# A change to a kernel

A Trainium2 kernel in raw Bass. Each change is traced through the code before it is run; then its result is given, and at the end why.

## The inputs

From the reference program:

~~~python
D_MODEL = 1024
BATCH = 1
SEQ = 256
DEPTH = 2
GRID_W = 64
CTX_LEN = 256
N_MIXERS = 2
N_HEADS = 16
HEAD_DIM = D_MODEL // N_HEADS
NA_KH = 8
NA_KW = 16
SWA_KV_HEADS = 4
SWA_GROUP = N_HEADS // SWA_KV_HEADS
SWA_WINDOW = 128
SWA_BLOCK = 128
D_FF = 4 * D_MODEL
ROPE_BASE = 10000.0
NORM_EPS = 1e-6
NEG_INF = -1e30
N_NA_LAYERS = (DEPTH + 1) // 2
N_SWA_LAYERS = DEPTH // 2
CHUNK = 64
Q_BLOCK = 128
N_A_LAYERS = DEPTH // 2
N_B_LAYERS = DEPTH - N_A_LAYERS
SSM_GROUP = 16
N_GROUPS = D_MODEL // SSM_GROUP
SSM_STATE = 64
HEAD_DIM_2 = 64
N_HEADS_2 = D_MODEL // HEAD_DIM_2
D_FF_2 = 2816
CONV_W = 3
EPS = 1e-6
DT_MIN = 1e-3
DT_MAX = 1e-1
_drawn_inputs = setup_inputs
def setup_inputs(seed=0):
    out = dict(first_inputs(seed))
    for name, value in second_inputs(seed + 1).items():
        if name != "x":
            out[name + "_2"] = value
    return out
def setup_inputs(seed=0):
    import zlib
    import numpy as np
    out = dict(_drawn_inputs(seed))
    spreads = {}
    factors = {'g_mix': 8.0,
     'g_mlp': 3.649,
     'na_q_gain': 8.0,
     'na_k_gain': 8.0,
     'na_rpb': 8.0,
     'swa_q_gain': 8.0,
     'swa_k_gain': 8.0,
     'swa_sink': 8.0,
     'a_norm_2': 7.7,
     'a_lam_re_2': 8.0,
     'a_b_re_2': 2.789,
     'a_b_im_2': 2.826,
     'a_c_re_2': 2.765,
     'a_c_im_2': 2.716,
     'kv_norm_2': 5.629,
     'k_norm_2': 8.0,
     'b_norm_2': 8.0,
     'b_q_norm_2': 8.0,
     'ffn_norm_2': 3.197,
     'ffn_conv_b_2': 4.74}
    for name, (base, spread) in spreads.items():
        noise = np.random.default_rng([zlib.crc32(name.encode()), seed]).standard_normal(out[name].shape)
        drawn = base * np.exp(spread * noise) if base else spread * noise
        out[name] = __import__('jax').numpy.asarray(drawn.astype(out[name].dtype))
    for name, factor in factors.items():
        out[name] = (out[name] * factor).astype(out[name].dtype)
    return out
~~~

## The kernel

This version passes the check below. Parts that the changes do not touch are left out, as marked.

~~~python
from contextlib import ExitStack, contextmanager
import numpy as np
import concourse.bass as bass
from concourse import mybir
ALU = mybir.AluOpType
ACT = mybir.ActivationFunctionType
AX = mybir.AxisListType
F32 = mybir.dt.float32
F32R = mybir.dt.float32r
P = 128
D = 1024
KT = D // P
SEQ = 256
TOK = 2 * SEQ
HEADS = 16
# ... lines 16 to 19 left out
FT = DFF2 // P
GRID_W = 64
UNIT = 1024
VW = 256
RING = 4
CREDIT = RING
# ... lines 26 to 33 left out
CH = 8
NCH = SEQ // CH
PAIRS = GROUPS // 2
QJ = 8
NQ = PAIRS // QJ
QH = QJ // 2
POW = CH + 1
N_ADA = 48
# ... lines 42 to 48 left out
def increments(s):
# ... lines 50 to 65 left out
    elif s.kind == "UP":
        c.update(g1=n // 2, a1=n // 2, conv=n // 2, d1=n // 2, a2=n // 2, d2=n // 2, a3=n // 2, f_lo=n // 2)
# ... lines 68 to 73 left out
    if s.ada:
        c.update(ada_read=sum(s.ada), mod=sum(s.ada) // 4)
    return c
def make_plan():
    stages = [
        Stage("ada_first", "ADA", 0),
        Stage("qk0", "QK", 16, tok=TOK, ada=(0, 1) * 8),
        Stage("v0", "V", 8, tok=TOK, ada=(1, 1, 1, 2, 2, 2, 1, 0)),
        Stage("wo0", "RES", 8, tok=TOK, ada=(1,) * 6 + (0, 0), norm=True, gate=(0, 2)),
        Stage("up0a", "MLP", HALF, tok=TOK, ada=(0, 1, 1, 1) * 4),
        Stage("down0a", "RES", 8, units=2, tok=TOK, ada=(1,) * 16, gate=(0, 5)),
        Stage("up0b", "MLP", HALF, tok=TOK, ada=(1, 2, 2, 2) * 4),
        Stage("down0b", "RES", 8, units=2, tok=TOK, norm=True, gate=(0, 5)),
        Stage("q1", "QK", 8),
        Stage("k1", "QK", 2, tok=TOK),
        Stage("v1", "V", 2, tok=TOK),
        Stage("wo1", "RES", 8, norm=True, gate=(1, 2)),
        Stage("up1a", "MLP", HALF),
        Stage("down1a", "RES", 8, units=2, gate=(1, 5)),
        Stage("up1b", "MLP", HALF),
        Stage("down1b", "RES", 8, units=2, norm=True, gate=(1, 5), prep=(("a", 0),)),
        Stage("win", "IN", 8, late="a"),
        Stage("glu", "GLU", 16, prep=(("ffn0", SEQ),)),
        Stage("fup0", "UP", 2 * FT, late="ffn0"),
        Stage("fdown0", "RES", 8, units=3, norm=True, prep=(("kv", 0), ("b", SEQ))),
# ... lines 99 to 101 left out
        Stage("wo2", "RES", 8, norm=True, prep=(("ffn1", SEQ),)),
        Stage("fup1", "UP", 2 * FT, late="ffn1"),
        Stage("fdown1", "RES", 8, units=3),
    ]
    total = {}
    tile0 = unit0 = 0
    for s in stages:
        s.base = dict(total)
        s.tile0, s.unit0 = tile0, unit0
        inc = increments(s)
        if s.name == "ada_first":
            inc = {"ada_read": FIRST_ADA, "mod": 4, "sq": KT}
        for k, v in inc.items():
            total[k] = total.get(k, 0) + v
        tile0 += s.tiles
# ... lines 117 to 120 left out
for _name, _n in [("gqk0", 16), ("gqk1", 10), ("gqk2", 16), ("g_mix", 32), ("g_mlp", 32), ("a_norm", 8), ("kv_norm", 8),
                  ("b_norm", 8), ("ffn_norm", 16), ("a_d", 8), ("conv_w", 2 * 3 * FT), ("conv_b", 2 * FT),
# ... lines 123 to 134 left out
def program(nc, weights, ada_w, ada_b, x_t, vecs, cons, bias_na, ssm_in, ssm_bc, scratch, out):
# ... lines 136 to 139 left out
    with ctx:
        base = (nc.sbuf_base + 63) // 64 * 64
        cursor = [base]
        def place(name, shape, dt=F32, at=None):
            size = int(np.prod(shape[1:])) * 4
            off = cursor[0] if at is None else at
            if at is None:
                cursor[0] += (size + 31) // 32 * 32
            return nc.alloc_sbuf_tensor_at(name, shape, dt, offset=off)
        raw = place("raw", [P, RING, UNIT])
        split_at = cursor[0]
        w_hi = place("w_hi", [P, RING, UNIT], F32R)
        w_lo = place("w_lo", [P, RING, UNIT], F32R)
        ada_at = cursor[0]
        ada_raw = place("ada_raw", [P, 2, UNIT])
        silu_row = place("silu_row", [P, 2, UNIT])
        h = place("h", [P, KT, TOK])
# ... lines 157 to 164 stand in the diff
        mod = place("mod", [P, 2, N_ADA, 2])
        gain = place("gain", [P, 2, 2, KT, 2])
        silu = place("silu", [P, KT, 2])
        silu_pad = place("silu_pad", [P, KT, 32])
        ada_sb = place("ada_sb", [P, P])
        ada_acc = place("ada_acc", [P, 2, 4, 2])
        zeros = place("zeros", [P, P])
        sq_at = cursor[0]
        sq = place("sq", [P, 2, TOK])
        rs = place("rs", [P, 2, TOK])
        rsn_at = cursor[0]
        rsn = place("rsn", [P, TOK])
        ssum = place("ssum", [P, TOK])
        tmp = place("tmp", [P, 2, TOK])
        ROOT2 = (ssum, rsn)
        half_eps = place("half_eps", [P, 1])
        whole_eps = place("whole_eps", [P, 1])
        hid_hi = place("hid_hi", [P, HALF, TOK], F32R, at=big)
        hid_lo = place("hid_lo", [P, HALF, TOK], F32R, at=big + 32768)
        ada_first = [[place(f"ada_first{n}{c}", [P, UNIT], at=at + c * 4096) for c in range(4)] for n, at in enumerate((big, big + 16384))]
        ada_first.append([place(f"ada_first2{c}", [P, UNIT], at=u_at + 8192 + c // 2 * 16384 + c % 2 * 4096) for c in range(4)])
        ada_first.append(ada_first[0])
        qk0 = place("qk0", [P, 16, TOK], at=big)
        val0 = place("val0", [P, 4, D], at=big + 32768)
        q1 = place("q1", [P, 8, SEQ], at=big)
        k1 = place("k1", [P, 2, TOK], at=big + 8192)
        turned = place("turned", [P, 10, SEQ], at=big + 16384)
        val1 = place("val1", [P, 4, 256], at=big + 32768)
        k2 = place("k2", [P, 8, SEQ], at=big)
        q2 = place("q2", [P, 8, SEQ], at=big + 8192)
        val2 = place("val2", [P, 2, D], at=big + 32768)
        at_ = big + 49152
        prob = place("prob", [P, 4, TOK], at=at_)
        prob_t = place("prob_t", [P, 4, TOK], at=at_ + 8192)
        late_y2 = place("late_y2", [P, 2, SEQ], at=big + 43008)
        col_v = place("col_v", [P, 4], at=rsn_at + 1024)
        col_y = place("col_y", [P, 4], at=rsn_at + 1056)
        stat = place("stat", [P, 4, 4, 2], at=rsn_at)
        neg_sink = place("neg_sink", [P, HEADS], at=rsn_at + 256)
        bias_sb = place("bias_sb", [P, 4, 2, SEQ], at=sq_at)
        sb_r = place("sb_r", [P, 3, 2, 384], at=big + 16384)
        sb_e = place("sb_e", [P, 2, 2, 384], at=big + 25600)
        sb_n = place("sb_n", [P, 2, 2, 384], at=at_)
# ... lines 208 to 215 stand in the diff
        f_h = place("f_h", [P, 2, SEQ], at=fx + 4096)
        f_g = place("f_g", [P, 2, SEQ], at=fx + 6144)
        pw = place("pw", [P, 3, 2, POW, PAIRS], at=big + 32768)
        bbar = place("bbar", [P, 2, PAIRS, SSM_H], at=big + 40960)
        b_in = place("b_in", [P, 2, PAIRS, SSM_H], at=big + 45056)
        rot0 = place("rot0", [P, 3, PAIRS, NCH], at=big + 49152)
        sv = place("sv", [P, 24, PAIRS], at=big + 61440)
        assert 3 * 2 * POW * PAIRS * 4 <= 8192
# ... lines 224 to 232 left out
        HOME0 = table_home("0", u_at, (sq_at + 4096, sq_at + 12288), PAIRS // 2)
        HOME1 = table_home("1", big + 32768, (big + 32768 + 25600, big + 32768 + 30208), PAIRS // 2)
        hid1_hi = place("hid1_hi", [P, HALF, SEQ], F32R, at=big)
        hid1_lo = place("hid1_lo", [P, HALF, SEQ], F32R, at=big + 16384)
# ... lines 237 to 239 left out
        s_bat = place("s_bat", [P, 2, QJ, 2, P], at=big + 32768)
        s_bat2 = place("s_bat2", [P, QJ, 2, P], at=big + 57344)
        BAT_TAB = [s_bat[:, 0], s_bat[:, 1], s_bat2[:, :], s_bat[:, 0]]
        s_ca = place("s_ca", [P, 2, QJ, 2, P], at=big + 16384)
        s_toep = place("s_toep", [P, 2, 2 * QJ, P], at=big)
        s_ca2 = place("s_ca2", [P, 2, QJ, 2, P], at=u_at)
        s_toep2 = place("s_toep2", [P, 2, 2 * QJ, P], at=u_at + 16384)
        CA_TAB = [s_ca[:, 0], s_ca[:, 1], s_ca2[:, 0], s_ca2[:, 1]]
        TOEP_TAB = [s_toep[:, 0], s_toep[:, 1], s_toep2[:, 0], s_toep2[:, 1]]
        u_sc = place("u_sc", [P, 2, CH, 4, NCH], at=big + 49152)
# ... lines 250 to 257 left out
        h_high = place("h_high", [P, 2, 2, QJ, NCH], at=big + 32768 + 8192)
        H_ST = [h_low[:, 0], h_low[:, 1], h_high[:, 0], h_high[:, 1]]
        y_t = place("y_t", [P, 2, CH, 8, SSM_H], at=big + 57344)
        y2 = place("y2", [P, 4, 4, 4, NCH], at=big + 16384)
        ge_z = place("ge_z", [P, 4, 4, 4, NCH], at=big + 24576)
        ge_s = place("ge_s", [P, 4, 4, 4, NCH], at=big)
        bank_pair = [ctx.enter_context(nc.psum_tensor(f"bank{i}", [P, 2, 512], F32)) for i in range(4)]
        psum = [bank_pair[i // 2][:, i % 2, :] for i in range(8)]
        TILE, SS, SS2, ADA_BANK = psum[0:4], psum[4], psum[5], psum[6]
# ... lines 267 to 271 left out
        def VC(name, i, n=1):
            return vec[:, bass.ds(VEC[name][0] + i, n)]
        def sem(name):
            return ctx.enter_context(nc.semaphore(name))
        raw_in = [sem(f"raw_in{i}") for i in range(RING)]
# ... lines 277 to 280 left out
        S = {
            "hi": sem("unit_hi"),
# ... lines 283 to 285 left out
            "mod": sem("mod_done"),
# ... lines 287 to 291 left out
            "f_lo": sem("dve_hidden_lo"),
# ... lines 293 to 339 left out
            def link(self, ins):
                self.until(self.mark(ins))
# ... lines 342 to 364 left out
        def table_events(s, u):
            lag = 1 if s.tok == TOK else 2
# ... lines 367 to 382 left out
                yield from range(n)
            else:
                with repeat(eng, n, chain, per) as i:
                    yield i
        NORM_TOK = {"mix0": TOK, "mlp0": TOK, "mix1": TOK}
        NORM_COLS = {n: slice(SEQ, TOK) for n in ("q2", "fup0", "fup1")}
        LATE = {s.name: s.more["late"] for s in ST.values() if s.more.get("late")}
        PREPARED = {"win": ("down1b", 1, 0), "k2": ("fdown0", 2, 0), "q2": ("fdown0", 2, 1),
                    "fup0": ("glu", 1, 0), "fup1": ("wo2", 1, 0)}
# ... lines 392 to 397 stand in the diff
        HANDOVER = {"v0": (("qk0", ("a1", "d1")),), "down0a": (("up0a", ("a1",)),), "up0b": (("down0a", ("d1",)),),
                    "down0b": (("up0b", ("a1",)),), "k1": (("q1", ("a1", "d1")),),
                    "v1": (("k1", ("a1", "d1")), ("q1", ("a1", "d1"))), "down1a": (("up1a", ("a1",)),),
                    "up1b": (("down1a", ("d1",)),), "down1b": (("up1b", ("a1",)),), "q2": (("k2", ("a1", "a3")),),
                    "v2": (("q2", ("a1", "a3")),)}
        MODS_NEEDED = {"mix0": 4, "mlp0": 10, "mix1": 16, "mlp1": 22}
        VAL = {"v0": val0, "v1": val1, "v2": val2}
        QK_DST = {"qk0": qk0, "q1": q1, "k1": k1, "k2": k2, "q2": q2}
        QK_GAIN = {"qk0": ("gqk0", 0), "q1": ("gqk1", 0), "k1": ("gqk1", 8), "k2": ("gqk2", 0), "q2": ("gqk2", 8)}
# ... lines 407 to 410 left out
        def norm_gain(name, kt, hf):
            if mod_norm(name):
                layer, which = mod_norm(name)
                return gain[:, layer, which, kt, hf:hf + 1]
# ... lines 415 to 419 left out
        def shift(name, kt, hf):
# ... lines 421 to 423 left out
            return mod[:, layer, 24 * which + kt, hf:hf + 1]
        ATT0, ATT1 = [], []
        for ctx_side in range(2):
            keys = TOK if ctx_side == 0 else SEQ
            for hp in range(KT):
                for qt in range(2):
                    at0 = ctx_side * SEQ + qt * P
                    heads = [(qk0[hb:hb + HD, hp, at0:at0 + P], qk0[hb:hb + HD, KT + hp, TOK - keys:TOK],
                              [val0[:, t, hp * P + hb:hp * P + hb + HD] for t in range((TOK - keys) // P, 4)])
                             for hb in (0, HD)]
                    ATT0.append((heads, keys, hp, ctx_side * SEQ, "ctx" if ctx_side else "na", qt))
        for hp in range(KT):
            for qt in range(2):
                heads = [(q1[hb:hb + HD, hp, qt * P:(qt + 1) * P], k1[hb:hb + HD, hp // 4, :],
                          [val1[:, t, (hp // 4) * P + hb:(hp // 4) * P + hb + HD] for t in range(4)]) for hb in (0, HD)]
                ATT1.append((heads, TOK, hp, 0, "swa", qt))
        @block.sync
        def _(sp):
# ... lines 442 to 463 left out
            for s in ST.values():
# ... lines 465 to 467 left out
                if any(g - 7 in ADA_AT for g in range(s.unit0, s.unit0 + s.tiles * s.units)):
                    for g in range(max(s.unit0, 3), s.unit0 + s.tiles * s.units):
                        load_unit(g, g % RING)
                        if g == RING - 1:
# ... lines 472 to 477 left out
                with repeat(sp, s.tiles // body) as i:
                    for jj in range(body):
                        for k in range(s.units):
                            n = jj * s.units + k
                            load_unit(i * (body * s.units) + (s.unit0 + n), (s.unit0 + n) % RING)
            last = ST["fdown1"]
# ... lines 484 to 488 left out
        def _(pe):
# ... lines 490 to 492 left out
            def ada_body(tiles, part):
                for kt in range(KT):
                    for c in range(4):
                        mm = pe.matmul(part[32 * c:32 * c + 32, 0:P], silu_pad[:, kt, :], tiles[c][:, kt * P:(kt + 1) * P],
                                       start=(kt == 0), stop=(kt == KT - 1), skip_group_check=True)
                mm.then_inc(ada_first_done, 1)
            def ada_total(first=0):
                at = 8 * first
                pe.matmul(ADA_BANK[:, at:at + 8], ada_sb[:, :], C("pick"), start=True, stop=True).then_inc(ada_first_sum, 1)
            def silu_rows(c):
                pe.wait_ge(row_copied, c) if c else pe.wait_ge(silu_d, 1)
                for kt in range(KT):
                    mm = pe.matmul(ROW_BANKS[kt // 4][:, kt % 4 * P:(kt % 4 + 1) * P],
                                   silu_pad[:, kt, c:c + 1].to_broadcast([P, P]), C("ident"), start=True, stop=True,
                                   skip_group_check=True)
                mm.then_inc(row_made, 1)
            OPER = {}
            for s in ST.values():
                OPER[s.name] = (u_hi, u_lo)
# ... lines 512 to 515 left out
            for n in ("fdown0", "fdown1"):
                OPER[n] = (f_hi, f_lo)
# ... lines 518 to 527 left out
            def table_kernel(n):
# ... lines 529 to 532 left out
                for ri in range(2):
                    for t in range(QH):
                        for hf in range(2):
                            hs = slice(hf * 64, hf * 64 + 64)
                            mm = pe.matmul((SS2, ADA_BANK)[hf][32 * t:32 * t + SSM_H, P:2 * P], home(n)["bbar"][hs, ri, pair_slice(n).start + t, :],
# ... lines 538 to 561 left out
            def bank_left(s, bank):
                for name, released in HANDOVER[s.name]:
                    p = ST[name]
                    tiles = [t for t in range(p.tiles) if (p.tile0 + t) % RING == bank]
# ... lines 566 to 569 left out
            def bank_free(s, i, jj, body):
                j = i * body + jj
                if s.name in HANDOVER and isinstance(j, int) and j < RING:
                    bank_left(s, (s.tile0 + jj) % RING)
# ... lines 574 to 583 left out
                    pe.wait_ge(ge_lo, 2 * (kt // 4) + 2)
                if s.name in PREPARED:
                    made, sets, k = PREPARED[s.name]
                    pe.wait_ge(S["ul"], value("ul", ST[made], sets * kt + k + 1))
                if s.name in HIDDEN:
                    made, n = HIDDEN[s.name]
                    pe.wait_ge(S[n], value(n, ST[made], kt + 1))
            def products(s, jj, slot, t, kt, first, final):
                hi, lo = OPER[s.name]
# ... lines 593 to 598 stand in the diff
            def first_tiles(s, body):
                for jj in range(lead(s)):
                    bank_free(s, 0, jj, body)
                for kt in range(KT):
                    if s.name == "qk0":
                        if kt in (1, 2, 4):
                            first_ada((kt + 2) // 2 if kt > 1 else 1)
                            first_total((kt + 2) // 2 if kt > 1 else 1)
                    operand_ready(s, kt)
                    for jj in range(lead(s)):
                        if kt == 0:
                            pe.wait_ge(S["lo"], CREDIT + s.unit0 + jj + 1)
                        mm = products(s, jj, (s.unit0 + jj) % RING, kt, kt, kt == 0, kt == KT - 1)
                        if kt == KT - 1:
                            mm.then_inc(S["unit"], 1)
            def gemm_tile(s, i, jj, body, rows=None):
# ... lines 615 to 618 left out
                if s.name in ("fdown0", "fdown1") and jj % 2 == 0:
                    pe.wait_ge(S["d1"], value("d1", ST["fup" + s.name[-1]], FT - 1 + jj // 2))
                total = {2: 16, 3: FT}.get(s.units, KT)
                sums = sums_inside(s, i * body + jj)
                for k in range(s.units):
                    n = jj * s.units + k
                    slot = (s.unit0 + n) % RING
# ... lines 626 to 639 left out
            def value_tile(s, i, jj, body):
                hi, lo = OPER[s.name]
# ... lines 642 to 646 left out
                slot = (s.unit0 + jj) % RING
                pe.wait_ge(S["lo"], i * body + (CREDIT + s.unit0 + jj + 1))
                for t in range(KT // 2):
                    kt = jj % 2 * (KT // 2) + t
                    first, final = kt == 0, kt == KT - 1
                    wh, wl = (w[:, slot, t * VW:(t + 1) * VW] for w in (w_hi, w_lo))
                    for tt in range(s.tok // P):
                        xs = slice(tt * P, (tt + 1) * P)
                        dst = TILE[jj // 2 % 2 * 2 + tt // 2][:, tt % 2 * VW:(tt % 2 + 1) * VW]
                        pe.matmul(dst, hi[:, kt, xs], wh, start=first and tt % 2 == 0, stop=False, skip_group_check=True)
                        pe.matmul(dst, lo[:, kt, xs], wh, start=False, stop=False, skip_group_check=True)
                        mm = pe.matmul(dst, hi[:, kt, xs], wl, start=False, stop=final, skip_group_check=True)
# ... lines 659 to 662 left out
            def sum_tile(s, j):
# ... lines 664 to 669 left out
                b2 = (s.tile0 + j) % 2
                pe.matmul(SUM_BANKS[b2][:, 0:s.tok], C("block"), sq[:, b2, 0:s.tok], start=True, stop=True).then_inc(S["p2"], 1)
            def row_total(name):
# ... lines 673 to 675 left out
                for n, part in enumerate((ssum[:, 0:s.tok], sq[:, last % 2, 0:s.tok])):
                    if n:
                        stage_end(pe, s, (squared,))
                    mm = pe.matmul(SS[:, 0:s.tok], C("ones"), part, start=(n == 0), stop=(n == 1))
                if name == "fdown0":
                    for t in range(2):
                        for n, part in enumerate((ssum[:, t * P:(t + 1) * P], sq[:, last % 2, t * P:(t + 1) * P])):
                            mm = pe.matmul(SS[:, SEQ + 2 * t:SEQ + 2 * t + 2], part, C("ones")[:, 0:2],
# ... lines 684 to 724 left out
            def first_ada(n):
                pe.wait_ge(ada_first_in[n], 64)
                ada_body([ada_first[n][c][:, :] for c in range(4)], TILE[3])
            def first_total(n):
                pe.wait_ge(ada_first_copied, n + 1)
                if n:
                    pe.wait_ge(S["mod"], CREDIT + n)
# ... lines 732 to 801 left out
            gemm("wo1"); row_total("wo1"); drained("wo1")
# ... lines 803 to 928 left out
        def _(act):
# ... lines 930 to 934 left out
            def split_unit(s, i, n, per):
# ... lines 936 to 939 left out
                act.wait_ge(raw_in[slot], i * (16 * per // RING) + 16 * (g // RING + 1))
                act.wait_ge(S["unit"], i * per + (g + 1))
                A(w_hi[:, slot, :], raw[:, slot, :], ACT.Copy).then_inc(S["hi"], 1)
# ... lines 943 to 945 left out
            def tile(s, i, jj, body, first=False):
                j = i * body + jj
                bank = TILE[(s.tile0 + jj) % RING]
                n_done = i * (body * s.units) + (CREDIT + s.unit0 + (jj + 1) * s.units)
                b2 = (s.tile0 + jj) % 2
                if s.kind == "QK":
                    act.wait_ge(S["unit"], n_done)
                    act.wait_ge(S["p2"], value("p2", s, j - 1))
                    A(sq[:, b2, 0:s.tok], bank[:, 0:s.tok], ACT.Square).then_inc(S["a1"], 1)
# ... lines 955 to 997 left out
                elif s.kind == "GLU" and jj % 2:
# ... lines 999 to 1001 left out
                    A(rs[:, pb, 0:SEQ], bank[:, 0:SEQ], ACT.Sigmoid).then_inc(S["a2"], 1)
# ... lines 1003 to 1007 left out
            def gate_input(s, pair, pb):
# ... lines 1009 to 1011 left out
                A(f_c[:, pb, :], f_g[:, pb, :], ACT.Identity, bias=VC("conv_b", layer * FT + pair),
                  scale=VC("conv_w", (layer * 3 + 2) * FT + pair)).then_inc(S["a1"], 1)
# ... lines 1014 to 1016 left out
            def hidden(s, pair, pb):
                act.wait_ge(S["d2"], value("d2", s, pair + 1))
                A(f_hi[:, bass.ds(pair, 1), :].rearrange("p a t -> p (a t)"), f_h[:, pb, :], ACT.Copy).then_inc(S["a3"], 1)
# ... lines 1020 to 1033 left out
            def late_norm(name):
# ... lines 1035 to 1038 left out
                else:
                    root(rsn[:, 0:SEQ], ssum[:, 0:SEQ]).then_inc(n_rs, 1)
# ... lines 1041 to 1086 left out
            def split_unit_at(g):
                slot = g % RING
                act.wait_ge(raw_in[slot], 16 * (g // RING + 1))
                act.wait_ge(S["unit"], g + 1)
                A(w_hi[:, slot, :], raw[:, slot, :], ACT.Copy).then_inc(S["hi"], 1)
            def first_copy(n):
# ... lines 1093 to 1095 left out
                A(ada_sb[:, :], TILE[3][:, 0:P], ACT.Copy).then_inc(ada_first_copied, 1)
# ... lines 1097 to 1126 left out
            root(rsn[:, :], ssum[:, :]).then_inc(n_rs, 1)
# ... lines 1128 to 1136 left out
            def table_kernel(n):
                act.wait_ge(pre_kout, 16 * CH * n)
                act.wait_ge(pre_k, n + 1)
                for t in range(QH):
                    for hf in range(2):
                        last = A(home(n)["kern"][:, 2 * t + hf, :], (SS2, ADA_BANK)[hf][32 * t:32 * t + SSM_H, P:2 * P], ACT.Copy)
# ... lines 1143 to 1149 left out
            def norm(k, name):
# ... lines 1151 to 1153 left out
                if k:
                    act.wait_ge(S["sq"], value("sq", ST[NORM_AFTER[name]], 1))
                    act.wait_ge(const_set, 2)
                    A(rsn[:, 0:tok], SS[:, 0:tok], ACT.Ln, scale=INV_D, bias=whole_eps[:, :]).then_inc(n_ln, 1)
                    act.wait_ge(n_ln, k)
                    A(rsn[:, 0:tok], rsn[:, 0:tok], ACT.Exp, scale=-0.5).then_inc(n_rs, 1)
                for kt in range(KT):
# ... lines 1161 to 1163 left out
                    for hf in range(tok // SEQ):
                        cs = slice(hf * SEQ, (hf + 1) * SEQ)
                        b = shift(name, kt, hf)
                        if b is None:
                            last = A(u_hi[:, kt, NORM_COLS.get(name, cs)], tmp[:, kt % 2, cs], ACT.Copy)
                        else:
                            last = A(u_hi[:, kt, cs], tmp[:, kt % 2, cs], ACT.Identity, bias=b)
# ... lines 1171 to 1191 left out
            def att_out_hi(groups, m, base):
                _, _, hp, at0, _, qt = groups[m]
                pr = (m + base) // 2
                if qt == 1:
                    act.wait_ge(att_o, m + base + 1)
                    A(u_hi[:, hp, at0:at0 + SEQ], psum[6 + pr % 2][:, 0:SEQ], ACT.Copy).then_inc(att_h, 1)
# ... lines 1198 to 1218 left out
            stage("wo1"); norm(3, "mlp1")
# ... lines 1220 to 1234 left out
            def y_copy(k, hf):
                A(y_t[:, k, :, hf:8:2, :].rearrange("p t a h -> p a t h"),
                  psum[4 + 2 * k + hf][:, :].rearrange("p (a t h) -> p a t h", a=4, t=CH), ACT.Copy).then_inc(ssm_ya, 1)
# ... lines 1238 to 1243 left out
            def gelu_hi(m):
# ... lines 1245 to 1247 left out
                A(u_hi[:, 4 * k:4 * k + 4, 0:SEQ].rearrange("p k (c s) -> p k c s", s=CH)[:, :, :, 4 * half:4 * half + 4],
# ... lines 1249 to 1268 left out
            stage("fup0"); stage("fdown0")
# ... lines 1270 to 1275 left out
            for n in range(KT + 4):
# ... lines 1277 to 1290 left out
                if 0 <= p < KT:
                    act.wait_ge(sb_o, p + 1)
                    A(u_hi[:, p, 0:SEQ], psum[6 + p % 2][:, 0:SEQ], ACT.Copy).then_inc(sb_h, 1)
            stage("wo2")
            stage("fup1"); stage("fdown1")
        @block.vector
        def _(dve):
            for n in ("lo", "mod", "d1", "d2", "d3", "conv", "f_lo", "dv", "ul", "g1"):
# ... lines 1299 to 1301 left out
            TT, STT, TS = dve.tensor_tensor, dve.scalar_tensor_tensor, dve.tensor_scalar
# ... lines 1303 to 1305 left out
            def lower(g_static, i, per):
                slot = g_static % RING
                dve.wait_ge(S["hi"], i * per + (CREDIT + g_static + 1))
                TT(w_lo[:, slot, :], raw[:, slot, :], w_hi[:, slot, :].bitcast(F32), ALU.subtract).then_inc(S["lo"], 1)
            def ada_unit(a):
# ... lines 1311 to 1316 left out
                if conds == 2:
                    dve.wait_ge(S["ada_read"], a)
                    STT(ADA_DUMP, raw_, 1.0, silu_row[:, 1, :], ALU.mult, ALU.mult, accum_out=ada_acc[:, b, a % 4, 1:2])
                STT(raw_, raw_, 1.0, silu_row[:, 0, :], ALU.mult, ALU.mult,
                    accum_out=ada_acc[:, b, a % 4, 0:1]).then_inc(S["ada_read"], 1)
                if a % 4 == 3:
                    dve.wait_ge(S["ada_read"], a + 1)
                    ms = slice(m - 3, m + 1)
                    TT(mod[:, layer, ms, 0:conds], ada_acc[:, b, :, 0:conds], adab[:, layer, ms, 0:conds],
                       ALU.add).then_inc(S["mod"], 1)
            def dcol(t, j, cols):
                return t[:, bass.ds(j, 1), cols].rearrange("p a t -> p (a t)")
            def tile(s, i, jj, body, first=False):
                j = i * body + jj
                bank = TILE[(s.tile0 + jj) % RING]
                b2 = (s.tile0 + jj) % 2
                n_done = i * (body * s.units) + (CREDIT + s.unit0 + (jj + 1) * s.units)
                all_ = slice(0, s.tok)
# ... lines 1335 to 1339 left out
                elif s.kind == "IN":
                    dve.wait_ge(S["unit"], n_done)
                    TT(u_sc[:, i, :, jj, :], bank[:, 0:SEQ].rearrange("p (c s) -> p s c", s=CH),
                       rsn[:, 0:SEQ].rearrange("p (c s) -> p s c", s=CH), ALU.mult).then_inc(S["d1"], 1)
                elif s.kind == "QK":
                    dve.wait_ge(S["a1"], value("a1", s, j + 1))
                    dve.tensor_copy(dcol(QK_DST[s.name], j, all_), bank[:, all_]).then_inc(S["d1"], 1)
                    if jj:
                        qk_scale(s, i, jj - 1, body)
                elif s.kind == "RES":
                    dve.wait_ge(S["unit"], n_done)
                    gate = s.more.get("gate")
                    if gate is None:
# ... lines 1353 to 1363 stand in the diff
                    if row_sums(s) and jj:
                        next_lo(s, j - 1, 0)
                        add_row(s, "a1", j - 1, jj - 1)
                        next_lo(s, j - 1, 1)
                elif s.kind == "MLP":
                    dve.wait_ge(S["a1"], value("a1", s, j + 1))
                    dve.wait_ge(S["d1"], value("d1", s, j - 1))
                    link(TT(tmp[:, b2, all_], rs[:, b2, all_], rs[:, b2, all_], ALU.mult))
                    hid_h, hid_l = HID[s.name]
                    TT(dcol(hid_l, j, all_), tmp[:, b2, all_], dcol(hid_h, j, all_).bitcast(F32), ALU.subtract).then_inc(S["d1"], 1)
                elif s.kind == "UP":
                    if first and jj < 2:
# ... lines 1376 to 1380 left out
                elif s.kind == "GLU" and jj % 2:
                    pb, pair = jj // 2, i * 2 + jj // 2
                    val = TILE[(s.tile0 + jj - 1) % RING]
# ... lines 1384 to 1386 left out
                    TT(dcol(h, pair, slice(0, SEQ)), tmp[:, pb, 0:SEQ], dcol(h, pair, slice(0, SEQ)), ALU.add).then_inc(S["d1"], 1)
# ... lines 1388 to 1390 left out
            def next_lo(s, j, k):
                prep = s.more.get("prep", ())
                if k < len(prep):
# ... lines 1394 to 1396 left out
                    STT(dcol(u_lo, j, slice(c0, c0 + SEQ)), dcol(h, j, slice(0, SEQ)), late_gain(name, j),
                        dcol(u_hi, j, slice(c0, c0 + SEQ)).bitcast(F32), ALU.mult, ALU.subtract).then_inc(S["ul"], 1)
            def late_mean(s, j):
                b2 = (s.tile0 + j) % 2
                dve.wait_ge(S["p2"], value("p2", s, j + 1))
                dve.wait_ge(S["d2"], value("d2", s, j - 1))
                STT(tmp[:, b2, 0:s.tok], (SS, SS2)[b2][:, 0:s.tok], -0.5 * INV_HD, rsn[:, 0:s.tok], ALU.mult,
                    ALU.add).then_inc(S["dv"], 1)
            def late_scale(s, j):
                b2 = (s.tile0 + j) % 2
                dst = QK_DST[s.name][:, j, 0:s.tok]
# ... lines 1408 to 1411 left out
                link(STT(dst, dst, VC(QK_GAIN[s.name][0], j + QK_GAIN[s.name][1]), y, ALU.mult, ALU.mult))
                STT(dst, v, 1.5, dst, ALU.add, ALU.mult).then_inc(S["d2"], 1)
            def late_norm(name):
                k = LATE_NORM[name]
                dve.wait_ge(S["sq"], value("sq", ST[NORM_AFTER[name]], 1))
                if name == "kv":
                    link(TS(rsn[:, 0:SEQ], SS[:, 0:SEQ], -0.5 * INV_D * EPS, -0.5 * EPS * EPS, ALU.mult, ALU.add))
# ... lines 1419 to 1422 left out
            def column_norm():
# ... lines 1424 to 1427 left out
                STT(y, v, 1.5, y, ALU.add, ALU.mult).then_inc(n_col, 1)
# ... lines 1429 to 1432 left out
            def gate_scaled(s, pair, pb):
                dve.wait_ge(S["unit"], pair * 2 + (CREDIT + s.unit0 + 2))
                dve.wait_ge(S["conv"], value("conv", s, pair - 1))
                TT(f_g[:, pb, :], TILE[(s.tile0 + 2 * pb + 1) % RING][:, 0:SEQ], rsn[:, 0:SEQ], ALU.mult).then_inc(S["g1"], 1)
            def gate_conv(s, pair, pb):
                layer = int(s.name[-1])
                val, gate = TILE[(s.tile0 + 2 * pb) % RING], f_g[:, pb, :]
                c = f_c[:, pb, :]
                dve.wait_ge(S["a1"], value("a1", s, pair + 1))
                link(STT(c[:, 1:SEQ], gate[:, 0:SEQ - 1], VC("conv_w", (layer * 3 + 1) * FT + pair), c[:, 1:SEQ],
                         ALU.mult, ALU.add))
                STT(c[:, 2:SEQ], gate[:, 0:SEQ - 2], VC("conv_w", (layer * 3) * FT + pair), c[:, 2:SEQ],
# ... lines 1445 to 1451 left out
            def hidden_lo(s, pair, pb):
                dve.wait_ge(S["a3"], value("a3", s, pair + 1))
                TT(dcol(f_lo, pair, slice(0, SEQ)), f_h[:, pb, :], dcol(f_hi, pair, slice(0, SEQ)).bitcast(F32),
                   ALU.subtract).then_inc(S["f_lo"], 1)
            def rope(tiles):
                for m in tiles:
                    dst = q1[:, m, :] if m < 8 else k1[:, m - 8, 0:SEQ]
# ... lines 1459 to 1462 left out
                    link(TT(dst, dst, C("cos"), ALU.mult))
                    TT(dst, dst, prob[:, m % 2, 0:SEQ], ALU.add).then_inc(rope_d, 1)
            def qk_scale(s, i, jj, body):
                j = i * body + jj
                b2 = (s.tile0 + jj) % 2
                dst = dcol(QK_DST[s.name], j, slice(0, s.tok))
# ... lines 1469 to 1472 left out
                link(STT(dst, dst, VC(QK_GAIN[s.name][0], j + QK_GAIN[s.name][1]), y, ALU.mult, ALU.mult))
                STT(dst, v, 1.5, dst, ALU.add, ALU.mult).then_inc(S["d2"], 1)
            LINKS = {"QK": 8, "MLP": 4, "UP": 2}
            def stage(name):
# ... lines 1477 to 1481 left out
                if s.more.get("gate"):
                    dve.wait_ge(S["mod"], CREDIT + 12 * s.more["gate"][0] + 2 * (s.more["gate"][1] + 1))
                n_links = LINKS.get(s.kind, 0)
                def one(i, first=False, last=False):
                    for jj in range(body):
                        if s.kind == "IN":
                            if i * body + jj == 0:
                                late_norm(LATE[s.name])
                            tile(s, i, jj, body, first)
                            lower(s.unit0 + jj + 3, i, per)
                            continue
                        for k in range(s.units):
                            n = jj * s.units + k
                            if s.kind == "UP" and jj % 2 == 0 and not (first and jj == 0):
                                gate_scaled(s, i * 2 + jj // 2 - 1, 1 - jj // 2)
                                if not first:
# ... lines 1498 to 1507 left out
                            if s.name in TABLES:
                                for piece, part in table_parts(s, i * per + n):
                                    tables(piece, part)
                        if LATE.get(s.name) in LATE_NORM and isinstance(i, int) and i * body + jj == 0:
                            late_norm(LATE[s.name])
                        tile(s, i, jj, body, first)
# ... lines 1514 to 1537 left out
                if name == "fdown1":
                    one(0)
                    one(1, last=True)
                elif s.kind == "UP":
                    one(0, first=True)
# ... lines 1543 to 1550 left out
                else:
                    for i in turns(dve, s, s.tiles // body, chain, n_links, (*WITH_ADA, *TABLES, *WHOLE, "wo1", "wo2", "glu", "fdown0")):
                        one(i)
            def gains(layer, which):
# ... lines 1555 to 1557 left out
                STT(gain[:, layer, which, :, 0:n], mod[:, layer, 8 + 24 * which:16 + 24 * which, 0:n], 1.0,
                    vec[:, a:a + 16].rearrange("p (k c) -> p k c", c=2)[:, :, 0:n], ALU.add, ALU.mult).then_inc(gain_done, 1)
            def first_mod(n):
                dve.wait_ge(ada_first_sum, n + 1)
                part = [t[:, 0, 0:16, :].rearrange("p (a k) c -> p a k c", a=2)[:, :, 2 * n:2 * n + 2, :] for t in (mod, adab)]
                TT(part[0], ADA_BANK[:, 8 * n:8 * n + 8].rearrange("p (a k c) -> p a k c", a=2, k=2), part[1],
                   ALU.add).then_inc(S["mod"], 1)
                dve.wait_ge(S["mod"], CREDIT + n + 1)
                a = VEC["g_mix"][0] + 4 * n
                STT(gain[:, 0, 0, 2 * n:2 * n + 2, :], mod[:, 0, 8 + 2 * n:10 + 2 * n, :], 1.0,
                    vec[:, a:a + 4].rearrange("p (k c) -> p k c", c=2), ALU.add, ALU.mult).then_inc(gain_done, 1)
                dve.wait_ge(gain_done, n + 1)
            def first_norm():
                halves = [(hf, slice(hf * SEQ, (hf + 1) * SEQ)) for hf in range(2)]
                for n in range(4):
                    first_mod(n)
                    for kt in (2 * n, 2 * n + 1):
# ... lines 1575 to 1577 left out
                        for hf, cs in halves:
                            last = STT(tmp[:, kt % 2, cs], h[:, kt, cs], norm_gain("mix0", kt, hf), rsn[:, cs], ALU.mult, ALU.mult)
# ... lines 1580 to 1583 left out
                    for kt in (2 * n, 2 * n + 1):
                        dve.wait_ge(n_hi, kt + 1)
                        for hf, cs in halves:
                            last = STT(u_lo[:, kt, cs], tmp[:, kt % 2, cs], shift("mix0", kt, hf), u_hi[:, kt, cs].bitcast(F32),
                                       ALU.add, ALU.subtract)
                        last.then_inc(n_lo, 1)
            def newton(k, tok):
                v, y = ssum[:, 0:tok], rsn[:, 0:tok]
# ... lines 1592 to 1596 left out
            def norm(k, name):
                tok = NORM_TOK.get(name, SEQ)
                if k and mod_norm(name):
                    layer, which = mod_norm(name)
                    dve.wait_ge(S["mod"], CREDIT + MODS_NEEDED[name])
# ... lines 1602 to 1613 left out
                for kt in () if k == 0 else range(KT + 1):
                    if kt < KT:
# ... lines 1616 to 1618 left out
                        for hf in range(tok // SEQ):
                            cs = slice(hf * SEQ, (hf + 1) * SEQ)
# ... lines 1621 to 1623 left out
                    if t >= 0:
                        dve.wait_ge(n_hi, 8 * k + t + 1)
                        for hf in range(tok // SEQ):
                            cs = slice(hf * SEQ, (hf + 1) * SEQ)
                            b = shift(name, t, hf)
                            us = NORM_COLS.get(name, cs)
                            hi = u_hi[:, t, us].bitcast(F32)
# ... lines 1631 to 1730 left out
            def tables(n, part):
# ... lines 1732 to 1737 left out
                if outputs:
                    length, dst = POW, H["ca"]
# ... lines 1740 to 1743 left out
                else:
                    length, dst = CH, H["ba"]
# ... lines 1746 to 1759 left out
                else:
                    TT(d, xr, ai, ALU.mult)
                    link(TT(t, xi, ar, ALU.mult))
                    if outputs:
                        STT(d, d, -1.0, t, ALU.mult, ALU.subtract).then_inc(made, 1)
# ... lines 1765 to 1798 left out
            def att_out_lo(groups, m, base):
                _, _, hp, at0, _, qt = groups[m]
                pr = (m + base) // 2
                if qt == 1:
                    dve.wait_ge(att_h, pr + 1)
                    us = (slice(None), hp, slice(at0, at0 + SEQ))
                    TT(u_lo[us], psum[6 + pr % 2][:, 0:SEQ], u_hi[us].bitcast(F32), ALU.subtract).then_inc(att_l, 1)
# ... lines 1806 to 1849 left out
            for q in range(NQ):
# ... lines 1851 to 1853 left out
                xs = psum[q][:, :].rearrange("p (j r c) -> p r j c", j=QJ, r=2)
# ... lines 1855 to 1867 left out
                hr, hi = H_ST[q][:, 0, :, to], H_ST[q][:, 1, :, to]
                TT(hr, hr, g_tmp[:, 1, :, fr], ALU.subtract)
                TT(hi, hi, g_tmp[:, 0, :, fr], ALU.add).then_inc(ssm_h, 1)
# ... lines 1871 to 1876 left out
            def gelu_argument(m):
                dve.wait_ge(ge_t, m + 1)
                STT(ge_z[:, m], ge_z[:, m], 1.0, y2[:, m], ALU.add, ALU.mult).then_inc(ge_a, 1)
# ... lines 1880 to 1882 left out
            def gelu_lo(m):
# ... lines 1884 to 1886 left out
                TT(us(u_lo), y2[:, m].rearrange("p s k c -> p k c s"), us(u_hi).bitcast(F32), ALU.subtract).then_inc(ge_lo, 1)
# ... lines 1888 to 1901 left out
            for n in range(KT + 4):
# ... lines 1903 to 1907 left out
                if p < KT:
# ... lines 1909 to 1915 left out
                    STT(sb_n[:, p % 2], sb_r[:, p % 3], -2.0, scores, ALU.mult, ALU.add).then_inc(sb_d1, 1)
                p = n - 4
                if 0 <= p < KT:
                    dve.wait_ge(sb_h, p + 1)
                    TT(u_lo[:, p, 0:SEQ], psum[6 + p % 2][:, 0:SEQ], u_hi[:, p, 0:SEQ].bitcast(F32), ALU.subtract).then_inc(sb_l, 1)
# ... lines 1921 to 1923 left out
        def _(pool):
# ... lines 1925 to 1935 left out
            for b in range(HEADS):
# ... lines 1937 to 1943 left out
                first = b % 2 * HEADS + b // 2 * 2
                pool.dma_start(bias_sb[:, b % 4, :, :], bias_na[first:first + 2].rearrange("h p k -> p h k")).then_inc(bias_in[b % 4], 16)
            pool.wait_ge(zero_set, 1)
            for q in range(NQ):
                for k in range(2):
                    pool.dma_start(toep_dram[q, :, k * QJ:(k + 1) * QJ, :],
                                   zeros[:, :].unsqueeze(1).to_broadcast([P, QJ, P])).then_inc(pre_zero, 16)
# ... lines 1951 to 2032 left out
        at, n = CON[name]
# ... lines 2034 to 2107 left out
    pair = lambda g: g.reshape(PAIRS, 2, STATES, -1).transpose(1, 2, 0, 3).reshape(P, PAIRS, -1)
# ... lines 2109 to 2125 left out
~~~

## The check

Each version is built for the chip and then run in the instruction-level simulator with its race detector on. The run must end, and the outputs must be finite and agree with the reference within bounds. A version can fail by a data race, a semaphore race, a deadlock, NaN or inf, wrong values, a read of memory that it has not written, or a refusal by the build. The simulator fills memory that was never written with NaN and refuses most reads of bytes that still belong to an earlier tile. The race detector takes semaphore waits and drains, with what follows from them, as order. Queue order serves between TensorE's matmuls and transposes, except in the row-tile case below; on another engine it does not order a compute instruction's write after an earlier compute instruction's read, whatever the distance. It also counts as data races, when nothing orders them, two engines on one PSUM bank and 32-partition quadrant, reads included; two matmuls from different row tiles of one tiling mode into one bank and quadrant; and two Pool instructions in which different Q7 cores both read or both write the same 16 partitions, the cores being counted from each operand's start partition. A wait on an engine's compute instruction covers its earlier compute instructions. Most reads of SBUF or PSUM bytes last written under another tensor's name are refused, padding included.

## Change 1, to the kernel above

~~~diff
--- before.py
+++ after.py
@@ -157,8 +157,8 @@
         big = cursor[0]
         cursor[0] += 64 * 1024
         u_at = cursor[0]
-        u_hi = place("u_hi", [P, KT, TOK], F32R)
-        u_lo = place("u_lo", [P, KT, TOK], F32R)
+        u_both = place("u_both", [P, 2, KT, TOK], F32R)
+        u_hi, u_lo = u_both[:, 0], u_both[:, 1]
         con = place("con", [P, N_CON])
         vec = place("vec", [P, N_VEC])
         adab = place("adab", [P, 2, N_ADA, 2])
@@ -208,8 +208,8 @@
         sb_w = place("sb_w", [P, 2, 2, 384], at=at_ + 6144)
         mask_r = place("mask_r", [P, 384], F32R, at=big + 40960)
         ident_r = place("ident_r", [P, P], F32R, at=big + 42496)
-        f_hi = place("f_hi", [P, FT, SEQ], F32R, at=big)
-        f_lo = place("f_lo", [P, FT, SEQ], F32R, at=big + FT * 1024)
+        f_both = place("f_both", [P, 2, FT, SEQ], F32R, at=big)
+        f_hi, f_lo = f_both[:, 0], f_both[:, 1]
         fx = big + 2 * FT * 1024
         f_c = place("f_c", [P, 2, SEQ], at=fx)
         f_sig = place("f_sig", [P, 2, SEQ], at=fx + 2048)
@@ -392,6 +392,7 @@
         LATE_NORM = {"a": 4, "ffn0": 5, "kv": 6, "ffn1": 7}
         ROOTS = {"mix0": 0, "mlp0": 1, "mix1": 2, "mlp1": 3}
         NORM_AFTER = {"mlp0": "wo0", "mix1": "down0b", "mlp1": "wo1", "a": "down1b", "ffn0": "glu", "kv": "fdown0", "ffn1": "wo2"}
+        JOINED = {"wo1": u_both, "fdown0": f_both, "wo2": u_both, "fdown1": f_both}
         NORM_BEFORE = {"qk0": 0, "up0a": 1, "q1": 2, "up1a": 3}
         HIDDEN = {"down0a": ("up0a", "d1"), "down0b": ("up0b", "d1"), "down1a": ("up1a", "d1"), "down1b": ("up1b", "d1"),
                   "fdown0": ("fup0", "f_lo"), "fdown1": ("fup1", "f_lo")}
@@ -593,6 +594,10 @@
                 wh, wl = w_hi[:, slot, t * P:(t + 1) * P], w_lo[:, slot, t * P:(t + 1) * P]
                 dst = TILE[(s.tile0 + jj) % RING][:, 0:s.tok]
                 xs = NORM_COLS.get(s.name, slice(0, s.tok))
+                if s.name in JOINED:
+                    pair = TILE[(s.tile0 + jj) % RING][:, :].rearrange("p (a t) -> p a t", a=2)
+                    pe.matmul(pair, wh, JOINED[s.name][:, :, kt, xs], start=first, stop=False)
+                    return pe.matmul(dst, wl, hi[:, kt, xs], start=False, stop=final)
                 pe.matmul(dst, wh, hi[:, kt, xs], start=first, stop=False)
                 pe.matmul(dst, wh, lo[:, kt, xs], start=False, stop=False)
                 return pe.matmul(dst, wl, hi[:, kt, xs], start=False, stop=final)
@@ -1353,11 +1358,16 @@
                         part = bank
                         if s.name in HIDDEN:
                             part = tmp[:, b2, :]
-                            link(TT(part[:, all_], bank[:, all_], rsn[:, all_], ALU.mult))
+                            link(TT(part[:, :].rearrange("p (a t) -> p a t", a=2), bank[:, :].rearrange("p (a t) -> p a t", a=2),
+                                    rsn[:, all_].unsqueeze(1).to_broadcast([P, 2, SEQ]), ALU.mult))
+                        link(TT(dcol(h, j, all_), part[:, SEQ:TOK], dcol(h, j, all_), ALU.add))
                         TT(dcol(h, j, all_), part[:, all_], dcol(h, j, all_), ALU.add).then_inc(S["d1"], 1)
                     else:
                         for hf in range(s.tok // SEQ):
                             cs = slice(hf * SEQ, (hf + 1) * SEQ)
+                            if s.name in JOINED:
+                                link(STT(dcol(h, j, cs), bank[:, SEQ:TOK], mod[:, gate[0], bass.ds(j + gate[1] * 8, 1), hf],
+                                         dcol(h, j, cs), ALU.mult, ALU.add))
                             last = STT(dcol(h, j, cs), bank[:, cs], mod[:, gate[0], bass.ds(j + gate[1] * 8, 1), hf],
                                        dcol(h, j, cs), ALU.mult, ALU.add)
                         last.then_inc(S["d1"], 1)
~~~

### Trace

1. Hunks in order.
 a. `u_hi`, `u_lo` become views of one tensor `u_both` [P, 2, KT, TOK] at `u_at`.
 b. `f_hi`, `f_lo` become views of `f_both` [P, 2, FT, SEQ] at `big`.
 c. A `JOINED` table names wo1, fdown0, wo2, fdown1 with the tensor each reads.
 d. `products` on TensorE: for JOINED stages one matmul of `wh` against hi and lo together fills 512 columns of a TILE bank, and `wl` against hi adds into columns 0:256.
 e. The RES branch without a gate on VectorE: the product with `rsn` covers both halves in `tmp`, a new linked add takes the upper half into `h`, and the old add takes the lower.
 f. The gated RES branch: a new linked STT for wo1 adds the upper half.

2. Hunk a, bytes. Before, `u_hi` was 8 * 512 * 4 = 16384 bytes, and `u_lo` followed at `u_at + 16384`. Now `u_both` is 2 * 16384 = 32768 bytes, with half 1 at the same offset. 16384 is a multiple of 32, so no rounding appears and `con` keeps its place. Aliases such as `s_toep2` at `u_at + 16384` cover the same bytes. Nothing moves.

3. Hunk b, bytes. DFF2 is 2816, so FT = 22. One half is 22 * 256 * 4 = 22528 = FT * 1024 bytes, which is where `f_lo` stood. `fx = big + 45056` remains the end of the pair. The addresses are unchanged.

4. Does any read now use a different name from the write? Writers go through `u_hi[...]`, `u_lo[...]`, `f_hi`, `f_lo`, which are views, so their bytes carry the names `u_both` and `f_both`, and the joined reads use those names. For wo1 the attention writes `u_hi[:, hp, at0:at0 + SEQ]` with at0 = 0 in every ATT1 entry, and `u_lo[us]` over the same columns. For wo2 the writes are `u_hi[:, p, 0:SEQ]` and `u_lo[:, p, 0:SEQ]`. The joined read takes `xs = slice(0, 256)`, since NORM_COLS holds only q2, fup0 and fup1. Columns 256:512, possibly stale, are not read. For fdown, `f_hi[:, bass.ds(pair, 1), :]` and `dcol(f_lo, pair, slice(0, SEQ))` fill pairs 0 to 21, all 256 columns. The name question closes with each byte written first.

5. Indexing a view rather than a tensor: `hi[:, kt, xs]`, `dcol(u_lo, ...)` and `f_hi[:, bass.ds(pair, 1), :]` now index access patterns. Static slicing of patterns is already done with `bank[:, ...]` and `BAT_TAB`; a `bass.ds` index on a pattern is a builder matter that the printed lines do not settle.

6. Hunk d, shapes. `pair` is [P, 2, 256] over a bank of 512 fp32, exactly 2 KiB. The moving operand `u_both[:, :, kt, 0:256]` is [P, 2, 256] with middle step 8 * 512 = 4096 elements; `f_both[:, :, kt, :]` has step 22 * 256 = 5632. That is 512 moving columns, the limit the Trainium skill's page "TensorE: Matmul & The Clock Gate" gives. Partitions come from dim 0 alone. The operands stay float32r on both sides.

7. Hunk d, accumulation by hand for wo1, tile 0. At kt = 0, `start=True` clears the bank's bits and writes 512 columns: lower wh·hi, upper wh·lo. The next matmul, `wl` by hi, has `start=False`; its columns 0:256 have the bit set, so it adds. At kt = 3 both add. At kt = 7 `stop=final` is set on the lower half only. The skill's "PSUM — Partial Sum Buffer" states that `last_mm` has no observable effect, so the upper values are complete. For fdown, 22 values of kt over 3 units follow the same course. The sum lower + upper is the three products of the old code.

8. Could the unclosed upper half trip the group check, as no `skip_group_check` is given? The clear unit is the whole 2 KiB bank, and the closing matmul lies in that bank and inside the opened range. No printed line shows the check's granularity, so some doubt stays.

9. Operand waits. Is lo read earlier than it used to be? The old second matmul read `lo[:, kt, xs]` directly after the first with no wait in `products` between them, so the waits ahead of the first already had to cover both; for fdown `operand_ready` waits `f_lo`, raised by `hidden_lo` after its wait on a3. The joined read needs the same events.

10. Bank release. The new VectorE reads of columns 256:512 all precede the instruction carrying `d1`: for fdown the multiply is linked, for wo2 the upper add is linked, for wo1 the upper STT is linked. The d1 count stays one per tile. The race check works by bank and quadrant, so wider PE writes touch no new bank; TILE is banks 0 to 3, while SS, SS2 and ADA_BANK are 4 to 6.

11. Hunk e, fdown. Every RES stage lacking a gate is fdown0, wo2 or fdown1, all in JOINED; no stage reads an unwritten upper half. `tmp[:, b2, :]` is 512 wide, and the multiply takes one PSUM input and `rsn[:, 0:256]` broadcast by two, shape [P, 2, 256] on all sides. At j = 0 (say b2 = 0): multiply, link, `h += tmp[256:512]`, link, `h += tmp[0:256]` with d1. At j = 2 the same `tmp` half is rewritten; the lower read at j = 0 is covered by the links of j = 1, later VectorE instructions whose completion was awaited. The last tile, j = 7, repeats this.

12. Does anything else hold `tmp` columns 256:512 during fdown? HOME0's second scratch begins at sq_at + 12288: sq 4096, rs 4096, rsn 2048, ssum 2048 add up to 12288, so it is `tmp`. The lower half was already overwritten in fdown, and HOME0 itself sits at `u_at`, where fdown0's prep writes `u_hi` and `u_lo`. A live table there during fdown0 would already be destroyed; fdown1 is the last stage.

13. wo2 and wo1. `part = bank`; the upper add reads one PSUM and one SBUF operand. The second instruction reads `h` after the link, so the read-after-write that the VectorE page warns of is closed. wo1 has tok = SEQ, hence one hf, and `slice(SEQ, TOK)` is the lo part.

14. Links inside loops. `LINKS` has no RES entry, so a rolled loop would miscount the chain. `turns` receives `"wo1", "wo2", ..., "fdown0"` in its static list, and fdown1 calls `one(0)` and `one(1, last=True)`. All four are unrolled with integer i, so link values are static.

15. Weighing. No race, stale read or count fault appears. The riskiest new access is the upper-half read of a TILE bank, closed by the `unit` wait before it and the links before d1. What remains is the group check with a half-width `stop`, and `bass.ds` on views. A pass is forecast.

Verdict before the run: it passes the check (chance of passing: 80 in 100).

### Result

The version passed the check.

## Why change 1 passed

A near version read memory that it had not written, or went out of bounds:

~~~text
RuntimeError: Attempt to read data for sbuf tensor u_both_57 (id: 14) accessed memory that's potentially conflicting with
  - u_hi_55 (line 148, 
~~~

From that version to this one:

~~~diff
--- before.py
+++ after.py
@@ -158,7 +158,6 @@
         cursor[0] += 64 * 1024
         u_at = cursor[0]
-        u_hi = place("u_hi", [P, KT, TOK], F32R)
-        u_lo = place("u_lo", [P, KT, TOK], F32R)
-        u_both = place("u_both", [P, 2, KT, TOK], F32R, at=u_at)
+        u_both = place("u_both", [P, 2, KT, TOK], F32R)
+        u_hi, u_lo = u_both[:, 0], u_both[:, 1]
         con = place("con", [P, N_CON])
         vec = place("vec", [P, N_VEC])
@@ -210,7 +209,6 @@
         mask_r = place("mask_r", [P, 384], F32R, at=big + 40960)
         ident_r = place("ident_r", [P, P], F32R, at=big + 42496)
-        f_hi = place("f_hi", [P, FT, SEQ], F32R, at=big)
-        f_lo = place("f_lo", [P, FT, SEQ], F32R, at=big + FT * 1024)
         f_both = place("f_both", [P, 2, FT, SEQ], F32R, at=big)
+        f_hi, f_lo = f_both[:, 0], f_both[:, 1]
         fx = big + 2 * FT * 1024
         f_c = place("f_c", [P, 2, SEQ], at=fx)
~~~

The change could most easily have broken at the tensor name under which the joined operand is read. `pe.matmul(pair, wh, JOINED[s.name][:, :, kt, xs], ...)` reads `u_both` or `f_both`, while the writers still say `u_hi`, `u_lo`, `f_hi`, `f_lo`. The line `u_hi, u_lo = u_both[:, 0], u_both[:, 1]`, with its `f_both` twin, makes those four names views, so every write is recorded under the tensor that the matmul reads.

The near version kept `u_hi` and `u_lo` as tensors of their own and laid `u_both` over them with `at=u_at`. Its addresses were equally right, yet the read of `u_both_57` was refused as conflicting with `u_hi_55`. The deciding rule is the check's: most reads of SBUF or PSUM bytes last written under another tensor's name are refused, this matmul's among them.

The arithmetic also holds. `start=first` opens all 512 columns, `wl` adds into columns 0:256, and VectorE adds columns `SEQ:TOK` into `h` before the instruction that raises `d1`.

On a chip. No chip run of this version is shown, and a pass in the simulator leaves that open.

The trace in hindsight. The forecast was right. Step 4 decided it: it names the writers, finds them to be views, and matches them to the joined reads, the very point on which the near version fell. Steps 2 and 3 recount correctly: 16384 and 22528 bytes per half, `fx` at `big` + 45056.

The result settles the doubts of steps 5 and 8: the builder takes `bass.ds` on a view, and the half-width `stop` is accepted. Step 9 leaned on `operand_ready`, partly left out, and step 14 on `turns`, also partly left out; the clean run supports both.

To carry over. When one instruction is made to read two buffers as one tensor, check that their writers go through views of that tensor; most reads of their bytes through a second tensor placed over the same addresses are refused by this check even where every byte lines up.
